# A change to a kernel

A Trainium2 kernel in raw Bass. Each change is traced through the code before it is run; then its result is given, and at the end why.

## The inputs

From the reference program:

~~~python
D_MODEL = 1024
BATCH = 1
SEQ = 256
DEPTH = 1
N_BRANCH = 4
BRANCH_W = D_MODEL // 4
HEAD_DIM = 64
POOL_WINDOWS = (2, 4, 8, 16)
POOL_GROUP = BRANCH_W // len(POOL_WINDOWS)
FOX_HEADS = BRANCH_W // HEAD_DIM
DSA_HEADS = BRANCH_W // HEAD_DIM
IDX_HEADS = 4
IDX_DIM = 64
DSA_TOPK = 256
CONV_W = 31
CONV_CH = BRANCH_W
N_GROUPS = 4
EXPERTS_PER_GROUP = 4
N_EXPERTS = N_GROUPS * EXPERTS_PER_GROUP
TOP_K_INNER = 2
D_FF_EXPERT = D_MODEL // 2
Q_BLOCK = 128
LN_EPS = 1e-5
NEG_INF = -1e30
DEEPNORM_ALPHA = (2.0 * DEPTH) ** 0.25
DEEPNORM_BETA = (8.0 * DEPTH) ** -0.25
SPLIT_SIZES = (
    BRANCH_W,
    FOX_HEADS * HEAD_DIM,
    FOX_HEADS * HEAD_DIM,
    FOX_HEADS * HEAD_DIM,
    FOX_HEADS,
    DSA_HEADS * HEAD_DIM,
    HEAD_DIM,
    HEAD_DIM,
    IDX_HEADS * IDX_DIM,
    IDX_DIM,
    IDX_HEADS,
    2 * CONV_CH,
    N_BRANCH * D_MODEL,
)
P_TOTAL = sum(SPLIT_SIZES)
kernel_name = "hybrid_pool_fox_dsa_conv_hmoe_deepnorm"
def setup_inputs(seed: int = 0) -> dict:
    key = jax.random.key(seed)
    ks = jax.random.split(key, 32)
    L, D = DEPTH, D_MODEL
    f32 = jnp.float32
    nrm = lambda k, shape, s: (jax.random.normal(k, shape, f32) * s)
    return {
        "x": nrm(ks[0], (BATCH, SEQ, D), 1.0),
        "ln_in_g": 1.0 + nrm(ks[1], (D,), 0.05),
        "ln_in_b": nrm(ks[2], (D,), 0.05),
        "w_in": nrm(ks[3], (L, D, P_TOTAL), D ** -0.5),
        "b_forget": 3.0 + nrm(ks[4], (L, FOX_HEADS), 0.5),
        "b_gate": nrm(ks[5], (L, N_BRANCH * D), 0.1),
        "pool_w": nrm(ks[6], (L, len(POOL_WINDOWS), POOL_GROUP, POOL_GROUP), POOL_GROUP ** -0.5),
        "pool_scale": 1.0 + nrm(ks[7], (L, BRANCH_W), 0.1),
        "conv_dw": nrm(ks[8], (L, CONV_W, CONV_CH), CONV_W ** -0.5),
        "conv_b": nrm(ks[9], (L, CONV_CH), 0.02),
        "conv_ln_g": 1.0 + nrm(ks[10], (L, CONV_CH), 0.05),
        "conv_ln_b": nrm(ks[11], (L, CONV_CH), 0.05),
        "w_branch": nrm(ks[12], (L, N_BRANCH, BRANCH_W, D), BRANCH_W ** -0.5),
        "w_out": nrm(ks[13], (L, D, D), D ** -0.5 * DEEPNORM_BETA),
        "ln1_g": 1.0 + nrm(ks[14], (L, D), 0.05),
        "ln1_b": nrm(ks[15], (L, D), 0.05),
        "router_g": nrm(ks[16], (L, D, N_GROUPS), D ** -0.5),
        "router_g_b": nrm(ks[17], (L, N_GROUPS), 0.01),
        "router_e": nrm(ks[18], (L, D, N_EXPERTS), D ** -0.5),
        "router_e_b": nrm(ks[19], (L, N_EXPERTS), 0.01),
        "expert_w_gate": nrm(ks[20], (L, N_EXPERTS, D, D_FF_EXPERT), D ** -0.5),
        "expert_w_up": nrm(ks[21], (L, N_EXPERTS, D, D_FF_EXPERT), D ** -0.5),
        "expert_w_down": nrm(ks[22], (L, N_EXPERTS, D_FF_EXPERT, D), D_FF_EXPERT ** -0.5 * DEEPNORM_BETA),
        "ln2_g": 1.0 + nrm(ks[23], (L, D), 0.05),
        "ln2_b": nrm(ks[24], (L, D), 0.05),
    }
def setup_inputs(seed=0):
    import zlib
    import numpy as np
    out = dict(_drawn_inputs(seed))
    spreads = {}
    factors = {'b_forget': 37.096,
     'b_gate': 3.403,
     'conv_b': 5.38,
     'conv_ln_g': 3.383,
     'conv_ln_b': 5.323,
     'router_g_b': 24.32,
     'router_e_b': 24.201}
    for name, (base, spread) in spreads.items():
        noise = np.random.default_rng([zlib.crc32(name.encode()), seed]).standard_normal(out[name].shape)
        drawn = base * np.exp(spread * noise) if base else spread * noise
        out[name] = __import__('jax').numpy.asarray(drawn.astype(out[name].dtype))
    for name, factor in factors.items():
        out[name] = (out[name] * factor).astype(out[name].dtype)
    return out
~~~

## The kernel

This version passes the check below. Parts that the changes do not touch are left out, as marked.

~~~python
import concourse.bass as bass
from concourse import mybir
from contextlib import ExitStack
def hybrid_trunk_kernel(nc: bass.Bass, a: dict, out: bass.AP):
    F32 = mybir.dt.float32
    I32 = mybir.dt.int32
    ALU = mybir.AluOpType
    ACT = mybir.ActivationFunctionType
    AX = mybir.AxisListType
    P = 128
    T, D = a["x"].shape[1], a["x"].shape[2]
    TB = T // P
    KC = D // P
    HALF = 512
    BW = D // 4
    DH = 64
    NH = BW // DH
# ... lines 18 to 40 left out
    sizes = dict(pool=BW, fq=BW, fk=BW, fv=BW, ff=NH, dq=BW, dk=DH, dv=DH, iq=BW, ik=DH, iw=NH,
                 conv=2 * BW, gate=NB * D)
# ... lines 43 to 54 left out
    vec_src, ROW, at = [], {}, 0
    for name, src in (("ln_in_g", a["ln_in_g"].rearrange("(c p) -> c p", p=P)),
                      ("ln_in_b", a["ln_in_b"].rearrange("(c p) -> c p", p=P)),
# ... lines 58 to 64 left out
        ROW[name] = at
        vec_src.append((at, src))
        at += src.shape[0]
    NROW = at
    NIN = 2 * KC
    ctx = ExitStack()
    with ctx:
        def sb(name, shape, dt=F32):
            return ctx.enter_context(nc.sbuf_tensor(name, shape, dt))
        def sem(name):
            return ctx.enter_context(nc.semaphore(name))
# ... lines 76 to 98 left out
        hT = sb("hT", [P, KC, T])
        lnp = sb("lnp", [P, 2, D])
        work = sb("work", [P, TB, D])
        ln1p = sb("ln1p", [P, 2, D])
        hn = sb("hn", [P, TB, D])
        vrows = early(0, [P], NROW)
        NGATE = NB * KC
        grows = early(0, [P], NGATE)
        vcol = sb("vcol", [P, NROW + NGATE])
# ... lines 108 to 126 left out
        fv = early(1, [TB, BW])
        misc = sb("misc", [P, TB, DH + 2 * NH])
        wflat = work[:, :, :].rearrange("p a n -> p (a n)")
# ... lines 130 to 135 left out
        convT = hT[:, 2 * (NB - 1):2 * NB, :]
# ... lines 137 to 144 left out
        logit = [lflat[:, 2 * T:D].rearrange("p (h k) -> p h k", h=NH), early(3, [NH, T])]
        alibi = lflat[:, D:2 * D].rearrange("p (h k) -> p h k", h=NH)
# ... lines 147 to 149 left out
        mv = sb("mv", [P, TB, 6])
# ... lines 151 to 169 left out
        yhi = moe_rounded(D)
        ylo = moe_rounded(D)
# ... lines 172 to 175 left out
        h1lo = rounded[RING + 2][:, 0:TB * D].rearrange("p (t n) -> p t n", t=TB)
        h1hi = rounded[RING + 2][:, TB * D:2 * TB * D].rearrange("p (t n) -> p t n", t=TB)
        def by_rows(t):
            return work[:, t, :].rearrange("p (j q i) -> p j i q", i=4, q=P)
# ... lines 180 to 182 left out
        npass_i = sb("npass_i", [P, 1], I32)
        acc = hn
        bank = ctx.enter_context(nc.psum_tensor("bank", [P, 8, HALF], F32))
        def pair_bank(i):
            return bank[:, i:i + 2, :].rearrange("p a (j k) -> p (a j) k", j=2)
        s_x = [sem(f"x_loaded{t}") for t in range(TB)]
        s_vin = sem("ln_in_rows_loaded")
        s_vr = sem("other_vector_rows_loaded")
        s_bf = sem("forget_bias_loaded")
        s_small = sem("small_params_loaded")
        s_slot = [sem(f"slot{i}_loaded") for i in range(RING)]
        s_lnp = sem("ln_params_loaded")
        s_brlo = sem("branch_split")
        s_wbhi = sem("w_branch_quarter_rounded")
        s_wblo = [sem(f"w_branch{i}_quarter_rest_rounded") for i in range(2)]
        s_wohi = sem("w_out_quarter_rounded")
        s_wolo = sem("w_out_quarter_rest_rounded")
        s_mTlo = sem("merged_rest_rounded")
        s_const = sem("constants_built")
        s_ppad = sem("pool_rows_padded")
        s_idf = sem("identity_built")
        s_vT = sem("vector_rows_turned")
# ... lines 205 to 210 stand in the diff
        s_hTd = sem("hT_by_vector")
        s_hn = sem("hn_ready")
        UNITS = ["iq", "ikdk", "misc", "dq", "fq", "fk", "fv", "pool", "convb", "conva"]
        s_unit = sem("unit_projected")
        s_uout = {u: sem(f"{u}_out_of_psum") for u in UNITS}
        s_gate = sem("gate_projected")
        s_hThi = sem("hT_rounded")
        s_hTlo = sem("hT_rest_rounded")
        s_hi = sem("gate_quarter_rounded")
        s_lo = sem("gate_quarter_rest_rounded")
        s_whi = {u: sem(f"{u}_weights_quarter_rounded") for u in ("s_fox", "s_val", "s_conv")}
        s_wlo = {u: sem(f"{u}_weights_quarter_rest_rounded") for u in ("s_fox", "s_val", "s_conv")}
        s_gout = sem("gate_out_of_psum")
        s_gsig = [sem("first_half_gate_sigmoid_done"), sem("second_half_gate_sigmoid_done")]
        s_idx = sem("indexer_scores_in_psum")
        s_rel = sem("indexer_relu_done")
        s_relu_used = sem("indexer_relu_used")
        s_sel = sem("selection_done")
        s_ls = sem("log_sigmoid_steps")
        s_lsa = sem("log_sigmoid_by_scalar")
        s_lsb = sem("log_sigmoid_spread")
        s_cum = sem("cumulated_in_psum")
# ... lines 233 to 257 left out
        s_z1 = sem("layer1_normalised")
        s_zT = sem("layer1_turned")
# ... lines 260 to 335 left out
        IDXC, DSAC = BW + 2 * DH, BW + DH + 2 * NH
# ... lines 337 to 356 left out
        def _(sp):
            for t in range(TB):
                sp.dma_start(work[:, t, :], x_v[:, t, :]).then_inc(s_x[t], 16)
            d = slot("s_idx", IDXC)
            n = BW + DH
# ... lines 362 to 369 left out
            sp.dma_start(slot("s_fox"), w_in[:, :, col["fq"]:col["fq"] + 2 * BW]).then_inc(s_slot[2], 16)
            v = slot("s_val")
            sp.dma_start(v[:, :, 0:BW], w_in[:, :, col["pool"]:col["pool"] + BW]).then_inc(s_slot[3], 16)
            sp.dma_start(v[:, :, BW:2 * BW], w_in[:, :, col["fv"]:col["fv"] + BW]).then_inc(s_slot[3], 16)
            sp.dma_start(slot("s_conv"), w_in[:, :, col["conv"]:col["conv"] + 2 * BW])\
                .then_inc(s_slot[4], 16)
            for t in range(8):
                dq, n = divmod(t, NB)
                slot_free(sp, f"g{t}")
                c = col["gate"] + n * D + dq * HALF
# ... lines 380 to 403 left out
            def load_pairs(body, half, first):
                for n in range(first, BODY * 6):
# ... lines 406 to 420 left out
            sp.dma_start(out_v[:, 0, 0:HALF], work[:, 0, 0:HALF]).then_inc(s_out, 16)
            sp.wait_ge(s_fin, 3)
            sp.dma_start(out_v[:, 1, 0:HALF], work[:, 1, 0:HALF]).then_inc(s_out, 16)
            sp.wait_ge(s_out, 16 * 4)
        @block.gpsimd
        def _(pool):
# ... lines 427 to 445 left out
            link(pool.iota(disti[:, :], [[1, T]], base=1, channel_multiplier=0))
            for g, w in enumerate(WINDOWS):
                r = slice(DH * (g % 2), DH * (g % 2) + DH)
                link(pool.tensor_scalar(rcnt[r, g // 2, 0:PADP], disti[r, 0:PADP], float(w), None, ALU.min))
                link(pool.memset(rcnt[r, g // 2, PADP:T], 1.0 / w))
            link(pool.iota(disti[:, 0:CAP], [[1, CAP]], base=0, channel_multiplier=0))
            link(pool.tensor_copy(slot_no[:, :], disti[:, 0:CAP]))
            link(pool.iota(disti[:, 0:NG], [[-1, NG]], base=NG, channel_multiplier=0))
            link(pool.tensor_copy(desc4[:, :], disti[:, 0:NG]))
            pool.memset(hpad[:, :, 0:PADC], 0.0).then_inc(s_const, 1)
            def affine(t, dst, lnp, done):
                link(pool.tensor_tensor(dst[:, t, :], work[:, t, :], lnp[:, 0, :], ALU.mult))
                pool.tensor_tensor(dst[:, t, :], dst[:, t, :], lnp[:, 1, :], ALU.add).then_inc(done, 1)
            pw = a["pool_w"][0]
            for g in range(4):
                pool.dma_start(poolw[DH * (g % 2):DH * (g % 2) + DH, g // 2, :], pw[g]).then_inc(s_small, 16)
            pool.dma_start(rbias[:, 0:NG], a["router_g_b"][0].partition_broadcast(P)).then_inc(s_small, 16)
            pool.dma_start(rbias[:, NG:NG + NE], a["router_e_b"][0].partition_broadcast(P)).then_inc(s_small, 16)
            pool.dma_start(rw[:, :, 0:NG], a["router_g"][0].rearrange("(k p) n -> p k n", p=P)).then_inc(s_small, 16)
            pool.dma_start(rw[:, :, NG:NG + NE], a["router_e"][0].rearrange("(k p) n -> p k n", p=P))\
                .then_inc(s_small, 16)
            pool.wait_ge(s_lnp, 32)
# ... lines 468 to 474 stand in the diff
            pool.memset(pooled[1][:, :, 0:PADP], 0.0).then_inc(s_ppad, 1)
            for name in ("s_val", "s_conv"):
                for q in range(4):
                    c = slice(q * QUARTER, (q + 1) * QUARTER)
                    pool.wait_ge(s_whi[name], q + 1)
                    pool.tensor_tensor(rounded[SLOT[name]][:, c], ring[:, SLOT[name], c],
# ... lines 481 to 487 stand in the diff
            pool.memset(moe_r[:, moe_at[0] - 2 * D:moe_at[0]].bitcast(F32), 0.0).then_inc(m_ylo, 2)
        @block.scalar
        def _(act):
            nln = [0]
            def root(t):
                nln[0] += 1
# ... lines 494 to 500 stand in the diff
                                          bank[:, bk + 2 * t + k0 // (KC // 2), c * P:(c + 1) * P],
                                          ACT.Identity, bias=vcol[:, ROW[bias] + k:ROW[bias] + k + 1],
                                          scale=vcol[:, ROW[gain] + k:ROW[gain] + k + 1])
                last.then_inc(done, 1)
            for r, src in vec_src[:2]:
# ... lines 506 to 515 stand in the diff
            unit_bank = {u: 2 + i % 2 for i, u in enumerate(UNITS)}
            def unit(name):
                act.wait_ge(s_unit, UNITS.index(name) + 1)
                return bank[:, unit_bank[name], :].rearrange("p (c t) -> p c t", c=2)
            def relu(b):
                act.wait_ge(s_idx, b + 1)
                if b:
                    act.wait_ge(s_relu_used, b)
                n = (b + 1) * P
                act.activation(rel[:, :, 0:n], pair_bank(4)[:, :, 0:n], ACT.Relu).then_inc(s_rel, 1)
            u = unit("iq")
            act.activation(iqT[:, :, :], u, ACT.Copy).then_inc(s_uout["iq"], 1)
            u = unit("ikdk")
            for src, dst in ((slice(0, DH), ikT), (slice(DH, P), dkT)):
                for half in (slice(0, DH), slice(DH, P)):
# ... lines 531 to 537 stand in the diff
                    act.wait_ge(s_unit, used)
                loaded(act, name)
                for q in range(4):
                    c = slice(q * QUARTER, (q + 1) * QUARTER)
                    act.activation(rounded[ROUNDED_AT[name]][:, c], ring[:, SLOT[name], c], ACT.Copy)\
                        .then_inc(s_whi[name], 1)
            unit_rounded("s_fox")
            u = unit("misc")
            act.activation(misc[:, :, :], u[:, :, 0:DH + 2 * NH], ACT.Copy).then_inc(s_uout["misc"], 1)
            relu(0)
            act.wait_ge(s_ls, 1)
            act.activation(fs[:, 2], fs[:, 1], ACT.Exp, scale=-1.0).then_inc(s_lsa, 1)
            u = unit("dq")
            act.activation(dqT[:, :, :], u, ACT.Copy, scale=SCALE).then_inc(s_uout["dq"], 1)
            act.wait_ge(s_ls, 2)
            act.activation(fs[:, 4], fs[:, 3], ACT.Ln).then_inc(s_lsa, 1)
            relu(1)
            unit_rounded("s_val", 4)
            def tile_rounded(t):
                if t < 2:
                    act.wait_ge(s_unit, (8, 10)[t])
                else:
                    act.wait_ge(s_gate, 2 * (t - 1))
# ... lines 561 to 566 left out
            act.activation(fqT[:, :, :], u, ACT.Copy, scale=SCALE).then_inc(s_uout["fq"], 1)
# ... lines 568 to 572 left out
            def exps(i):
# ... lines 574 to 576 left out
                for hh in range(NH):
                    last = act.activation(logit[b][:, hh, 0:n], logit[b][:, hh, 0:n], ACT.Exp,
                                          bias=smx[:, i // TB, b, 0, hh:hh + 1],
# ... lines 580 to 582 left out
            def turned(kc):
# ... lines 584 to 595 left out
            def gate_out(t, b):
# ... lines 597 to 600 left out
                for c in (2 * b, 2 * b + 1):
                    r = NROW + n * KC + dq * 4 + c
                    last = act.activation(gated(4 * dq + c)[:, n, :], bank[:, b, c % 2 * T:(c % 2 + 1) * T],
                                          ACT.Sigmoid if dq else ACT.Identity, bias=vcol[:, r:r + 1])
# ... lines 605 to 620 left out
            turned(0)
            tile_rounded(2)
            gate_out(1, 0)
            turned(0)
            gate_out(1, 1)
            turned(1)
# ... lines 627 to 633 left out
            turned(0)
# ... lines 635 to 639 left out
            turned(0)
            tile_rounded(6)
            gate_out(5, 0)
            turned(1)
# ... lines 644 to 647 left out
            for q in range(2):
                r = slice(DH * q, DH * q + DH)
                for j in range(2):
                    c = ROW["pool_scale"] + j
                    last = act.activation(poolT[r, j, :], bank[r, 2 + q, j * T:(j + 1) * T],
                                          ACT.Copy, scale=vcol[r, c:c + 1])
# ... lines 654 to 673 left out
            for c in range(2):
                last = act.activation(convT[:, c, :], bank[:, 7, c * T:(c + 1) * T], ACT.Silu,
                                      bias=vcol[:, ROW["conv_ln_b"] + c:ROW["conv_ln_b"] + c + 1],
                                      scale=vcol[:, ROW["conv_ln_g"] + c:ROW["conv_ln_g"] + c + 1])
# ... lines 678 to 700 left out
            turned_rows(0, s_zT, 0, "ln1_g", "ln1_b", s_h1Ta)
            root(1)
            turned_rows(0, s_zT, 0, "ln1_g", "ln1_b", s_h1Ta, KC // 2)
            turned_rows(1, s_zT, 0, "ln1_g", "ln1_b", s_h1Ta)
# ... lines 705 to 707 left out
            for t in range(TB):
                act.activation(acc[:, t, :], work[:, t, :], ACT.Copy, scale=ALPHA).then_inc(m_acc, 1)
# ... lines 710 to 720 left out
            with act.Fori(0, act.snap(npass * (PAIRS // BODY))) as body:
                for j in range(BODY):
# ... lines 723 to 727 left out
                    act.wait_ge(m_g, it + 1)
                    act.activation(silu_g[:, :], bank[:, 0, :], ACT.Silu).then_inc(m_silu, 1)
                    act.wait_ge(m_hT, it + 1)
                    act.activation(hexT[:, :], bank[:, 4, :], ACT.Copy).then_inc(m_hTo, 1)
                    act.wait_ge(m_y0, it + 1)
                    act.activation(yhi[:, 0:HALF], bank[:, 5, :], ACT.Copy).then_inc(m_yhi, 1)
                    if j % 2:
                        act.wait_ge(m_xg, group * 4 + 5)
                        gathered(0).then_inc(m_xga, 1)
                    act.wait_ge(m_y, it + 1)
                    act.activation(yhi[:, HALF:D], bank[:, 6, :], ACT.Copy).then_inc(m_yhi, 1)
            root(0)
            root(1)
            for t in range(TB):
                act.wait_ge(s_fin, 2 * t + 2)
                act.dma_start(out_v[:, t, HALF:D], work[:, t, HALF:D]).then_inc(s_out, 16)
        @block.tensor
        def _(pe):
            def stay_warm(bk, n):
                for _ in range(n):
                    pe.transpose(bank[:, bk, 0:P], ident[:, :], ident[:, :])
            pe.wait_ge(s_idf, 1)
            stay_warm(7, 22)
            pe.wait_ge(s_vin, 32)
            pe.transpose(bank[:, 4, 0:NIN], vrows[0:NIN, :], ident[0:NIN, 0:NIN]).then_inc(s_vT, 1)
            def turn_rows(ready, bk, done):
                for t in range(TB):
                    pe.wait_ge(ready, t + 1)
                    for k in range(KC):
# ... lines 757 to 764 stand in the diff
                i = nunit[0]
                if i >= 2:
# ... lines 767 to 779 stand in the diff
                for t in range(TB):
                    for k in range(KC):
                        last = pe.matmul(o[:, t, 0:width], hT[:, k, t * P:(t + 1) * P],
                                         w[:, k, c0:c0 + width], start=(k == 0), stop=(k == KC - 1))
                last.then_inc(s_unit, 1)
            PRODUCTS = ((0, 0), (0, 1), (1, 0))
            def weight_parts(name):
                return [rounded_slot(ROUNDED_AT[name]), rounded_slot(SLOT[name])]
            def by_channel_parts(w, c0, rest=None):
                o = start_unit()
                for c in range(BW // P):
                    for k in range(KC):
                        if rest and c == 0 and k % 2 == 0:
                            pe.wait_ge(rest, k // 2 + 1)
                        for hpart, wpart in PRODUCTS:
                            last = pe.matmul(o[:, c, :], w[wpart][:, k, c0 + c * P:c0 + (c + 1) * P],
                                             hT_part[hpart][:, k, :], start=(k == 0 and hpart == wpart),
                                             stop=(k == KC - 1 and hpart == 1))
                last.then_inc(s_unit, 1)
            def by_token_parts(w, c0, rest):
                o = start_unit()
                for t in range(TB):
                    for k in range(KC):
                        if t == 0 and k % 2 == 0:
                            pe.wait_ge(rest, k // 2 + 1)
                        for hpart, wpart in PRODUCTS:
                            last = pe.matmul(o[:, t, :], hT_part[hpart][:, k, t * P:(t + 1) * P],
                                             w[wpart][:, k, c0:c0 + BW], start=(k == 0 and hpart == wpart),
                                             stop=(k == KC - 1 and hpart == 1))
                last.then_inc(s_unit, 1)
            def scores(qT, kT, shared, b, done):
                n = (b + 1) * P
                o = pair_bank(4)
                for j in range(2):
                    for par in range(2):
                        r = slice(DH * par, DH * par + DH)
                        k = kT[r, 0:n] if shared else kT[r, j, 0:n]
# ... lines 817 to 828 stand in the diff
            by_token(w, BW, DH + 2 * NH)
            pe.wait_ge(s_uout["iq"], 1)
            pe.wait_ge(s_uout["ikdk"], 1)
            scores(iqT, ikT, True, 0, s_idx)
            by_channel(w, 0, BW)
            pe.wait_ge(s_rel, 1)
            scores(iqT, ikT, True, 1, s_idx)
            pe.wait_ge(s_hTlo, 1)
            w = weight_parts("s_fox")
            by_channel_parts(w, 0, s_wlo["s_fox"])
            by_channel_parts(w, BW)
            pe.wait_ge(s_vr, 16 * (len(vec_src) - 1))
            pe.transpose(bank[:, 7, 0:NROW], vrows[:, :], ident[0:NROW, 0:NROW])
            pe.transpose(bank[:, 7, NROW:NROW + NGATE], grows[:, :], ident[0:NGATE, 0:NGATE]).then_inc(s_vT, 1)
            pe.wait_ge(s_lsb, 2)
            pe.wait_ge(s_const, 1)
            o = pair_bank(0)
            for hh in range(NH):
                h = 2 * (hh % 2) + hh // 2
                pe.matmul(o[:, hh, :], lsb[:, 0, h, :], tri[:, P:P + T], start=True, stop=False)
                pe.matmul(o[:, hh, :], lsb[:, 1, h, :], tri[:, 0:T], start=False, stop=True)
            pe.matmul(bank[:, 6, 0:NH], tri[:, P:2 * P], fs[:, 5, 0, :], start=True, stop=True)
            pe.matmul(bank[:, 6, NH:2 * NH], tri[:, 2 * P:3 * P], fs[:, 5, 0, :], start=True, stop=False)
# ... lines 852 to 854 left out
            by_token_parts(w, BW, s_wlo["s_val"])
# ... lines 856 to 863 left out
            by_channel_parts(w, BW, s_wlo["s_conv"])
# ... lines 865 to 990 left out
                            last = pe.matmul(o, w[wpart][:, 2 * n + kc, c % 4 * P:(c % 4 + 1) * P],
                                             br_part[bpart][:, n, kc, :], start=(kc == 0 and bpart == wpart),
                                             stop=(kc == 1 and wpart == 1))
                last.then_inc(s_up, 1)
            def out_part(c, t):
                for j in range(2):
                    w = [rounded_slot(i) for i in WO_PART[j]]
                    pe.wait_ge(s_mTlo, c + 1)
                    pe.wait_ge(s_wolo, c // 2 * 2 + j + 1)
                    for mpart, wpart in PRODUCTS:
                        last = pe.matmul(bank[:, 4 + 2 * t + j, :], merged_part(c, mpart)[:, t * P:(t + 1) * P],
                                         w[wpart][:, c, :], start=(c == 0 and mpart == wpart),
                                         stop=(c == KC - 1 and mpart == 1))
                    if c == KC - 1:
                        last.then_inc(s_o, 1)
                if (c, t) == (3, 1):
                    last.then_inc(s_ohalf, 1)
            for c in range(KC):
                up(c)
            for c in range(4):
                for t in range(TB):
                    out_part(c, t)
            for t in range(TB):
                for c in range(4, KC):
                    out_part(c, t)
            turn_rows(s_z1, 0, s_zT)
            for t in range(TB):
                pe.wait_ge(s_h1Ta, t + 2)
                if t:
                    pe.wait_ge(s_h1Td, 1)
                for k in range(KC):
                    last = pe.matmul(bank[0:NG + NE, 4 + t, 0:P], rw[:, k, :], hT[:, k, t * P:(t + 1) * P],
                                     start=(k == 0), stop=(k == KC - 1))
                last.then_inc(s_rtT, 1)
            for t in range(TB):
                pe.wait_ge(s_rtTo, t + 1)
                last = pe.transpose(bank[:, 6, t * 32:t * 32 + NG + NE], lgT[0:NG + NE, t * P:(t + 1) * P],
                                    ident[0:NG + NE, 0:NG + NE])
            last.then_inc(s_rt, 1)
            stay_warm(7, 24)
            pe.wait_ge(s_mask, 1)
            mask = rt[:, 12, :, :]
            o = bank[:, 1, 0:TB * NE]
            pe.matmul(o[:, 0:TB * NE], tri[:, P:2 * P], mask.rearrange("p t e -> p (t e)"),
                      start=True, stop=False)
            pe.matmul(o[:, NE:2 * NE], tri[:, 2 * P:3 * P], mask[:, 0, :], start=False, stop=True)\
                .then_inc(s_rank, 1)
            pe.matmul(bank[:, 7, 0:NE], tri[:, 2 * P:3 * P], mask[:, 0, :], start=True, stop=False)
            pe.matmul(bank[:, 7, 0:NE], tri[:, 2 * P:3 * P], mask[:, 1, :], start=False, stop=True)\
                .then_inc(s_tot, 1)
            def gather(b):
                for k in (2 * b, 2 * b + 1):
# ... lines 1043 to 1063 left out
            with pe.Fori(0, pe.snap(npass * (PAIRS // BODY))) as body:
                for j in range(BODY):
# ... lines 1066 to 1116 left out
                    def down(half, part):
                        w = weights(4 + part)
                        for f in (2 * part, 2 * part + 1):
                            for e in range(2):
                                last = pe.matmul(bank[CAP * e:CAP * e + CAP, 5 + half, :],
                                                 hexT[:, f * P + CAP * e:f * P + CAP * e + CAP],
                                                 w[:, e, f % 2 * D + half * HALF:f % 2 * D + (half + 1) * HALF],
# ... lines 1124 to 1143 left out
        def _(dve):
            n = [0]
            def chain(ins):
                n[0] += 1
                ins.then_inc(s_dch, 1)
                return n[0]
            def link(ins):
                dve.wait_ge(s_dch, chain(ins))
            nln = [0]
            def half_stats(t, src, i):
                link(dve.bn_stats(stats[:, t, i, :], src))
            def row_var(t, parts):
                link(dve.bn_aggr(mv[:, t, 0:2], stats[:, t, 0:parts, :]))
                dve.tensor_scalar(mv[:, t, 2:3], mv[:, t, 1:2], EPS, None, ALU.add).then_inc(s_var, 1)
            def row_stats(t, src, width):
                parts = (width + HALF - 1) // HALF
                for i in range(parts):
                    w = width // parts
                    last = dve.bn_stats(stats[:, t, i, :], src[:, i * w:(i + 1) * w])
                link(last)
                row_var(t, parts)
            def inverse_std(t):
                nln[0] += 1
                dve.wait_ge(s_std, nln[0])
# ... lines 1168 to 1184 stand in the diff
                                             bank[:, bk + 2 * t + 1, c * P:(c + 1) * P],
# ... lines 1186 to 1193 stand in the diff
                c = slice(q * QUARTER, (q + 1) * QUARTER)
                dve.wait_ge(s_whi["s_fox"], q + 1)
                dve.tensor_tensor(rounded[SLOT["s_fox"]][:, c], ring[:, SLOT["s_fox"], c],
                                  rounded[ROUNDED_AT["s_fox"]][:, c], ALU.subtract)\
                    .then_inc(s_wlo["s_fox"], 1)
            dve.wait_ge(s_uout["misc"], 1)
            dve.wait_ge(s_bf, 16)
            link(dve.tensor_tensor(fs[:, 0], misc[:, :, DH + NH:DH + 2 * NH],
                                   bforget[:, :].unsqueeze(1).broadcast_to([P, TB, NH]), ALU.add))
            link(dve.tensor_scalar(fs[:, 1], fs[:, 0], -1.0, None, ALU.mult))
            dve.tensor_tensor(fs[:, 1], fs[:, 0], fs[:, 1], ALU.max).then_inc(s_ls, 1)
            dve.wait_ge(s_lsa, 1)
            dve.tensor_scalar(fs[:, 3], fs[:, 2], 1.0, None, ALU.add).then_inc(s_ls, 1)
            def index_score(b):
                m = (b + 1) * P
                dve.wait_ge(s_rel, b + 1)
                for h in range(NH):
                    hh = 2 * (h % 2) + h // 2
                    w = misc[:, b, DH + h:DH + h + 1]
                    if h == 0:
                        ins = dve.tensor_scalar(score[b][:, :], rel[:, hh, 0:m], w, None, ALU.mult)
                    else:
                        ins = dve.scalar_tensor_tensor(out=score[b][:, :], in0=rel[:, hh, 0:m], scalar=w,
                                                       in1=score[b][:, :], op0=ALU.mult, op1=ALU.add)
                    link(ins)
                dve.tensor_tensor(score[b][:, :], score[b][:, :], causal[:, T - m:T], ALU.add)\
                    .then_inc(s_relu_used, 1)
                dve.wait_ge(s_relu_used, b + 1)
            def select(b):
# ... lines 1223 to 1226 left out
                link(dve.tensor_scalar(s, s, TAKEN / 2, NEG, ALU.is_gt, ALU.mult))
                link(dve.tensor_tensor(s, s, causal[:, T - (b + 1) * P:T], ALU.add))
# ... lines 1229 to 1245 left out
            dve.tensor_copy(vcol[:, NIN:NROW + NGATE], bank[:, 7, NIN:NROW + NGATE]).then_inc(s_vcol, 1)
            dve.wait_ge(s_cum, 1)
            dve.tensor_copy(cq[:, :, :], bank[:, 6, 0:TB * NH].rearrange("p (t h) -> p t h", t=TB))
            dve.scalar_tensor_tensor(out=fbias0[:, :, :], in0=pair_bank(0)[:, :, 0:P], scalar=-1.0,
                                     in1=causal[:, P:T].unsqueeze(1).broadcast_to([P, NH, P]),
                                     op0=ALU.mult, op1=ALU.add)
            dve.scalar_tensor_tensor(out=fbias1[:, :, :], in0=pair_bank(0), scalar=-1.0,
                                     in1=causal[:, :].unsqueeze(1).broadcast_to([P, NH, T]),
                                     op0=ALU.mult, op1=ALU.add).then_inc(s_cumo, 1)
# ... lines 1255 to 1259 left out
            def probs(i):
# ... lines 1261 to 1264 left out
                for hh in range(NH):
                    last = dve.tensor_scalar(logit[b][:, hh, :], logit[b][:, hh, :], s[:, 2, hh:hh + 1],
                                             None, ALU.mult)
                last.then_inc(s_prob, 1)
            def fox(b):
# ... lines 1270 to 1272 left out
                for hh in range(NH):
                    h = 2 * (hh % 2) + hh // 2
                    last = dve.scalar_tensor_tensor(out=logit[b][:, hh, :], in0=pair_bank(4)[:, hh, 0:m],
                                                    scalar=cq[:, b, h:h + 1], in1=fb[:, hh, :],
                                                    op0=ALU.add, op1=ALU.add)
                link(last)
                negmax(b)
            def dsa(b):
                m = (b + 1) * P
                for hh in range(NH):
                    h = 2 * (hh % 2) + hh // 2
                    last = dve.scalar_tensor_tensor(out=alibi[:, hh, 0:m], in0=dist[:, T - m:T],
                                                    scalar=-SLOPES[h], in1=score[b][:, :],
                                                    op0=ALU.mult, op1=ALU.add)
# ... lines 1287 to 1289 left out
                link(dve.tensor_tensor(logit[b][:, :, :], pair_bank(4)[:, :, 0:m], alibi[:, :, 0:m], ALU.add))
                negmax(TB + b)
            done = [0, 0]
            def tap(taps):
                for j in taps:
                    for c in range(2):
                        w = vcol[:, ROW["conv_dw"] + 2 * j + c:ROW["conv_dw"] + 2 * j + c + 1]
                        src = hpad[:, c, j:j + T]
                        if j == 0:
                            b = ROW["conv_b"] + c
                            ins = dve.tensor_scalar(convy[:, c, :], src, w, vcol[:, b:b + 1], ALU.mult, ALU.add)
                        else:
                            dve.wait_ge(s_dch, done[c])
                            ins = dve.scalar_tensor_tensor(out=convy[:, c, :], in0=src, scalar=w,
                                                           in1=convy[:, c, :], op0=ALU.mult, op1=ALU.add)
                        if j == CONV_W - 1 and c == 1:
                            ins.then_inc(s_conv, 1)
                        else:
                            done[c] = chain(ins)
# ... lines 1309 to 1321 left out
            dve.tensor_tensor(hpad[:, :, PADC:PADC + T], bank[:, 3, :].rearrange("p (c t) -> p c t", c=2),
                              glu[:, :, :], ALU.mult).then_inc(s_uout["conva"], 1)
# ... lines 1324 to 1346 left out
            for g, w in enumerate(WINDOWS):
                dst = pooled[g % 2]
                j0 = g // 2
                link(dve.tensor_tensor(dst[:, j0:2, PADP:], src[:, j0:2, PADP:],
                                       src[:, j0:2, PADP - w // 2:PADP + T - w // 2], ALU.add))
                r = slice(DH * (g % 2), DH * (g % 2) + DH)
                link(dve.tensor_tensor(pmean[r, g // 2, :], dst[r, g // 2, PADP:], rcnt[r, g // 2, :], ALU.mult))
# ... lines 1354 to 1364 left out
            for t in range(TB):
                row_stats(t, bank[:, 6, t * T:(t + 1) * T], BW)
            for t in range(TB):
                inverse_std(t)
            for t in range(TB):
                last = normalise(t, bank[:, 6, t * T:(t + 1) * T], glu[:, t, :])
# ... lines 1371 to 1389 left out
            for c in range(KC):
# ... lines 1391 to 1395 left out
                dve.tensor_tensor(g, bank[:, at:at + 2, :].rearrange("p a (n t) -> p (a n) t", n=2), g,
                                  ALU.mult).then_inc(s_mixp, 1)
# ... lines 1398 to 1400 left out
                link(dve.tensor_tensor(g[:, 0:2], g[:, 0:2], g[:, 2:4], ALU.add))
                dve.tensor_tensor(g[:, 0], g[:, 0], g[:, 1], ALU.add).then_inc(s_mix, 1)
# ... lines 1403 to 1411 left out
            def residual(t, j):
                dve.wait_ge(s_o, 2 * t + j + 1)
                c = slice(j * HALF, (j + 1) * HALF)
                link(dve.scalar_tensor_tensor(out=work[:, t, c], in0=hn[:, t, c], scalar=ALPHA,
                                              in1=bank[:, 4 + 2 * t + j, :], op0=ALU.mult, op1=ALU.add))
            for t in range(TB):
                for j in range(2):
                    residual(t, j)
                    half_stats(t, work[:, t, j * HALF:(j + 1) * HALF], j)
                row_var(t, 2)
                inverse_std(t)
                normalise(t, work[:, t, :], work[:, t, :]).then_inc(s_z1, 1)
            turned_rows(1, s_zT, 0, "ln1_g", "ln1_b", s_h1Td)
# ... lines 1425 to 1435 left out
            link(dve.tensor_tensor(lg, bank[:, 6, 0:TB * 32].rearrange("p (t n) -> p t n", t=TB)[:, :, 0:NG + NE],
                                   rbias[:, :].unsqueeze(1).broadcast_to([P, TB, NG + NE]), ALU.add))
# ... lines 1438 to 1441 left out
            def first_max(v, val, hot, s):
                link(dve.tensor_reduce(val, v, AX.X, ALU.max))
                link(dve.tensor_tensor(s, v, val.unsqueeze(2).broadcast_to([P, rows, EPG]), ALU.is_equal))
                link(dve.tensor_tensor(s, s, order, ALU.mult))
# ... lines 1446 to 1454 left out
            link(dve.scalar_tensor_tensor(out=v2, in0=hot1, scalar=TAKEN, in1=v1, op0=ALU.mult, op1=ALU.add))
# ... lines 1456 to 1458 left out
            link(dve.tensor_tensor(chosen, hot1, hot2, ALU.add))
            dve.tensor_tensor(R[12].rearrange("p t (g j) -> p t g j", g=NG), hotg4, by_group(chosen),
                              ALU.mult).then_inc(s_mask, 1)
# ... lines 1462 to 1468 left out
            link(dve.tensor_tensor(R[14], ranks, R[12], ALU.mult))
# ... lines 1470 to 1479 left out
            def pass_ranks(q):
                for t in range(TB):
                    last = dve.tensor_scalar(rankp[:, q * GROUPS:(q + 1) * GROUPS, t, :],
                                             R[14][:, t].rearrange("p (i e) -> p i e", e=4),
                                             -1.0 - CAP * q, None, ALU.add)
# ... lines 1485 to 1493 left out
            link(dve.tensor_reduce(npass_f[:, PASSES:PASSES + 1], npass_f[:, 0:PASSES], AX.X, ALU.add))
# ... lines 1495 to 1497 left out
            link(dve.tensor_reduce(R[10][:, :, 0], R[8][:, :, 0:NG], AX.X, ALU.add))
            link(dve.tensor_scalar(R[10][:, :, 1:NR], e2, 1.0, None, ALU.add))
            link(dve.reciprocal(R[10][:, :, 0:NR], R[10][:, :, 0:NR]))
            link(dve.tensor_tensor(R[9][:, :, 0:NG], R[10][:, :, 1:NR],
                                   R[10][:, :, 0:1].broadcast_to([P, TB, NG]), ALU.mult))
            link(dve.tensor_tensor(R[9][:, :, NG:2 * NG], R[9][:, :, 0:NG], e2, ALU.mult))
            for hot, c in ((hot1, 0), (hot2, NG)):
                link(dve.tensor_tensor(by_group(hot), by_group(hot), R[9][:, :, c:c + NG].unsqueeze(3)
                                       .broadcast_to([P, TB, NG, EPG]), ALU.mult))
            link(dve.tensor_tensor(by_group(hot1), by_group(hot1), by_group(hot2), ALU.add))
            link(dve.tensor_tensor(R[13].rearrange("p t (g j) -> p t g j", g=NG), hotg4, by_group(hot1),
                                   ALU.mult))
# ... lines 1510 to 1525 left out
            def merged(i):
                half, t = divmod(i, 2)
                o = acc[:, t, half * HALF:(half + 1) * HALF]
                return dve.tensor_tensor(o, o, bank[:, MERGED_IN[i], :], ALU.add)
            dve.wait_ge(s_np, 1)
            npass = dve.value_load(npass_i[0:1, 0:1], min_val=1, max_val=PASSES)
            with dve.Fori(0, dve.snap(npass * (PAIRS // BODY))) as body:
                for j in range(BODY):
# ... lines 1534 to 1547 left out
                    dve.scalar_tensor_tensor(out=hexp[:, :], in0=silu_g[:, :], scalar=wslot[:, 0:1],
                                             in1=bank[:, 1, :], op0=ALU.mult, op1=ALU.mult).then_inc(m_h, 1)
# ... lines 1550 to 1573 left out
            def scaled(t, c):
                link(dve.scalar_tensor_tensor(out=work[:, t, c], in0=acc[:, t, c], scalar=mv[:, t, 0:1],
                                              in1=ln1p[:, 0, c], op0=ALU.subtract, op1=ALU.mult))
                dve.scalar_tensor_tensor(out=work[:, t, c], in0=work[:, t, c], scalar=mv[:, t, 4:5],
                                         in1=ln1p[:, 1, c], op0=ALU.mult, op1=ALU.add).then_inc(s_fin, 1)
            for t in range(TB):
                inverse_std(t)
                scaled(t, slice(0, HALF))
                scaled(t, slice(HALF, D))
_INS = ["x", "ln_in_g", "ln_in_b", "w_in", "b_forget", "b_gate", "pool_w", "pool_scale", "conv_dw", "conv_b",
# ... lines 1584 to 1602 left out
~~~

## The check

Each version is built for the chip and then run in the instruction-level simulator with its race detector on. The run must end, and the outputs must be finite and agree with the reference within bounds. A version can fail by a data race, a semaphore race, a deadlock, NaN or inf, wrong values, a read of memory that it has not written, or a refusal by the build. The simulator fills memory that was never written with NaN and refuses most reads of bytes that still belong to an earlier tile. The race detector takes semaphore waits and drains, with what follows from them, as order. Queue order serves between TensorE's matmuls and transposes, except in the row-tile case below; on another engine it does not order a compute instruction's write after an earlier compute instruction's read, whatever the distance. It also counts as data races, when nothing orders them, two engines on one PSUM bank and 32-partition quadrant, reads included; two matmuls from different row tiles of one tiling mode into one bank and quadrant; and two Pool instructions in which different Q7 cores both read or both write the same 16 partitions, the cores being counted from each operand's start partition. A wait on an engine's compute instruction covers its earlier compute instructions. Most reads of SBUF or PSUM bytes last written under another tensor's name are refused, padding included.

## Change 1, to the kernel above

~~~diff
--- before.py
+++ after.py
@@ -205,6 +205,7 @@
         s_vcol = sem("vector_columns_ready")
         s_var = sem("row_variance_ready")
         s_std = sem("row_std_ready")
+        s_shift = sem("first_rows_shift_ready")
         s_z = sem("x_normalised")
         s_xT = sem("x_turned")
         s_hTa = sem("hT_by_scalar")
@@ -468,7 +469,7 @@
             for t in range(TB):
                 pool.wait_ge(s_z, t + 1)
                 affine(t, hn, lnp, s_hn)
-            pool.wait_ge(s_xT, TB)
+            pool.wait_ge(s_xT, 2 * TB)
             pool.wait_ge(s_hn, TB)
             pool.memset(poolv[:, :, 0:PADP], 0.0)
             pool.memset(pooled[0][:, :, 0:PADP], 0.0)
@@ -481,7 +482,7 @@
                                        rounded[ROUNDED_AT[name]][:, c], ALU.subtract).then_inc(s_wlo[name], 1)
             pool.wait_ge(s_lnp, 64)
             for t in range(TB):
-                pool.wait_ge(s_zT, t + 1)
+                pool.wait_ge(s_zT, 2 * t + 2)
                 affine(t, work, ln1p, s_h1)
             pool.wait_ge(m_disp, 1)
             pool.memset(comb[:, 1, :].bitcast(F32), 0.0).then_inc(m_zero, 1)
@@ -494,7 +495,7 @@
                 act.wait_ge(s_var, nln[0])
                 act.activation(mv[:, t, 3:4], mv[:, t, 2:3], ACT.Sqrt).then_inc(s_std, 1)
             def turned_rows(t, turned, bk, gain, bias, done, k0=0):
-                act.wait_ge(turned, t + 1)
+                act.wait_ge(turned, 2 * t + 2)
                 for k in range(k0, k0 + KC // 2):
                     c = k - k0
                     last = act.activation(hT[:, k, t * P:(t + 1) * P],
@@ -506,10 +507,17 @@
                 act.dma_start(vrows[r:r + src.shape[0], :], src).then_inc(s_vin, 16)
             act.dma_start(bforget[:, :], a["b_forget"][0].partition_broadcast(P)).then_inc(s_bf, 16)
             root(0)
+            act.wait_ge(s_shift, 1)
+            act.activation(work[:, 0, :], work[:, 0, :], ACT.Identity, bias=mv[:, 0, 5:6], scale=mv[:, 0, 4:5])\
+                .then_inc(s_z, 1)
             root(1)
             act.wait_ge(s_vcol, 1)
             for t in range(TB):
-                turned_rows(t, s_xT, 0, "ln_in_g", "ln_in_b", s_hTa)
+                act.wait_ge(s_xT, 2 * t + 1)
+                for k in range(KC // 2):
+                    act.activation(hT[:, k, t * P:(t + 1) * P], bank[:, 2 * t, k * P:(k + 1) * P], ACT.Identity,
+                                   bias=vcol[:, ROW["ln_in_b"] + k:ROW["ln_in_b"] + k + 1],
+                                   scale=vcol[:, ROW["ln_in_g"] + k:ROW["ln_in_g"] + k + 1]).then_inc(s_hTa, 1)
             loaded(act, "s_idx")
             act.dma_start(lnp[:, 0, :], a["ln_in_g"].partition_broadcast(P)).then_inc(s_lnp, 16)
             act.dma_start(lnp[:, 1, :], a["ln_in_b"].partition_broadcast(P)).then_inc(s_lnp, 16)
@@ -531,7 +539,7 @@
                     last = act.activation(dst[half, :], u[src, 0, :], ACT.Copy)
             last.then_inc(s_uout["ikdk"], 1)
             act.wait_ge(s_unit, 2)
-            act.wait_ge(s_hTd, TB)
+            act.wait_ge(s_hTd, TB * KC // 2)
             act.activation(hT_part[0], hT[:, :, :], ACT.Copy).then_inc(s_hThi, 1)
             def unit_rounded(name, used=None):
                 if used:
@@ -757,8 +765,9 @@
                         c = k % (KC // 2)
                         last = pe.transpose(bank[:, bk + 2 * t + k // (KC // 2), c * P:(c + 1) * P],
                                             work[:, t, k * P:(k + 1) * P], ident[:, :])
-                    last.then_inc(done, 1)
-            stay_warm(7, 18)
+                        if c == KC // 2 - 1:
+                            last.then_inc(done, 1)
+            stay_warm(7, 10)
             turn_rows(s_z, 0, s_xT)
             nunit = [0]
             def start_unit():
@@ -767,13 +776,16 @@
                     pe.wait_ge(s_uout[UNITS[i - 2]], 1)
                 nunit[0] += 1
                 return bank[:, 2 + i % 2, :].rearrange("p (c t) -> p c t", c=2)
-            def by_channel(w, c0, width):
+            def by_channel(w, c0, width, first=False):
                 o = start_unit()
                 m = min(P, width)
                 for c in range((width + P - 1) // P):
-                    for k in range(KC):
+                    for i in range(KC):
+                        k = i // 2 + KC // 2 * (i % 2)
+                        if first and c == 0:
+                            pe.wait_ge(s_hTd if i % 2 else s_hTa, KC // 2 + i // 2 + 1)
                         last = pe.matmul(o[0:m, c, :], w[:, k, c0 + c * P:c0 + c * P + m], hT[:, k, :],
-                                         start=(k == 0), stop=(k == KC - 1))
+                                         start=(i == 0), stop=(i == KC - 1))
                 last.then_inc(s_unit, 1)
             def by_token(w, c0, width):
                 o = start_unit()
@@ -817,12 +829,9 @@
                         last = pe.matmul(o[:, 2 * par + j, 0:n], qT[r, j, b * P:(b + 1) * P], k,
                                          start=True, stop=True)
                 last.then_inc(done, 1)
-            stay_warm(7, 20)
-            pe.wait_ge(s_hTa, TB)
-            pe.wait_ge(s_hTd, TB)
             loaded(pe, "s_idx")
             w = slot("s_idx", IDXC)
-            by_channel(w, 0, BW)
+            by_channel(w, 0, BW, True)
             by_channel(w, BW, 2 * DH)
             loaded(pe, "s_dsa")
             w = slot("s_dsa", DSAC)
@@ -1168,17 +1177,28 @@
                 link(dve.reciprocal(mv[:, t, 4:5], mv[:, t, 3:4]))
             def normalise(t, src, dst):
                 return dve.tensor_scalar(dst, src, mv[:, t, 0:1], mv[:, t, 4:5], ALU.subtract, ALU.mult)
-            for t in range(TB):
-                dve.wait_ge(s_x[t], 16)
-                row_stats(t, work[:, t, :], D)
-            for t in range(TB):
-                inverse_std(t)
-                normalise(t, work[:, t, :], work[:, t, :]).then_inc(s_z, 1)
+            dve.wait_ge(s_x[0], 16)
+            row_stats(0, work[:, 0, :], D)
+            inverse_std(0)
+            dve.scalar_tensor_tensor(out=mv[:, 0, 5:6], in0=mv[:, 0, 0:1], scalar=-1.0, in1=mv[:, 0, 4:5],
+                                     op0=ALU.mult, op1=ALU.mult).then_inc(s_shift, 1)
+            dve.wait_ge(s_x[1], 16)
+            row_stats(1, work[:, 1, :], D)
             dve.wait_ge(s_vT, 1)
             dve.tensor_copy(vcol[:, 0:NIN], bank[:, 4, 0:NIN]).then_inc(s_vcol, 1)
+            inverse_std(1)
+            normalise(1, work[:, 1, :], work[:, 1, :]).then_inc(s_z, 1)
             dve.wait_ge(s_vcol, 1)
+            for t in range(TB):
+                dve.wait_ge(s_xT, 2 * t + 2)
+                for k in range(KC // 2, KC):
+                    c = k - KC // 2
+                    dve.tensor_scalar(hT[:, k, t * P:(t + 1) * P], bank[:, 2 * t + 1, c * P:(c + 1) * P],
+                                      vcol[:, ROW["ln_in_g"] + k:ROW["ln_in_g"] + k + 1],
+                                      vcol[:, ROW["ln_in_b"] + k:ROW["ln_in_b"] + k + 1], ALU.mult, ALU.add)\
+                        .then_inc(s_hTd, 1)
             def turned_rows(t, turned, bk, gain, bias, done):
-                dve.wait_ge(turned, t + 1)
+                dve.wait_ge(turned, 2 * t + 2)
                 for k in range(KC // 2, KC):
                     c = k - KC // 2
                     last = dve.tensor_scalar(hT[:, k, t * P:(t + 1) * P],
@@ -1186,8 +1206,6 @@
                                              vcol[:, ROW[gain] + k:ROW[gain] + k + 1],
                                              vcol[:, ROW[bias] + k:ROW[bias] + k + 1], ALU.mult, ALU.add)
                 last.then_inc(done, 1)
-            for t in range(TB):
-                turned_rows(t, s_xT, 0, "ln_in_g", "ln_in_b", s_hTd)
             dve.wait_ge(s_hThi, 1)
             dve.tensor_tensor(hT_part[1], hT[:, :, :], hT_part[0], ALU.subtract).then_inc(s_hTlo, 1)
             for q in range(4):
~~~

### Trace

1. The diff in order:
- New semaphore `s_shift`.
- Pool: the `s_xT` wait goes from TB (2) to 2*TB (4), and the `s_zT` waits become 2t+2.
- ACT `turned_rows` waits for 2t+2.
- ACT: after `root(0)`, `work[:, 0, :]` is normalised in place with bias `mv[:, 0, 5:6]` and scale `mv[:, 0, 4:5]`, incrementing `s_z`. A new loop writes `hT` k 0..3 from bank 2t, with one `s_hTa` increment each.
- ACT `s_hTd` wait becomes TB*KC//2 = 8.
- PE `turn_rows`: two increments per row tile; warm-up goes from 18 to 10.
- PE `by_channel`: order k = 0,4,1,5,2,6,3,7, with waits per matmul when `first`.
- PE: 20 warm transposes and the two full waits before the first unit are removed.
- DVE: reordered prologue, a shift computed into `mv[:, 0, 5:6]`, and a loop writing `hT` k 4..7 from bank 2t+1 with one `s_hTd` increment each. The old `turned_rows` calls go.

2. Does the new prologue deadlock? DVE waits for `s_x[0]`, raises `s_var` to 1, and waits for `s_std` 1. ACT `root(0)` supplies that. DVE raises `s_shift`, then does row 1 and raises `s_var` to 2. ACT runs its Identity after `s_shift` 1, then `root(1)` after `s_var` 2. DVE meanwhile waits for `s_vT`, which PE raises after `s_vin` 32; both of those DMAs are issued by ACT before `root(0)`. `s_vcol` reaches 1, `inverse_std(1)` gets `s_std` 2, and `s_z` reaches 2. No cycle is seen.

3. Who writes the new operands? `mv` is `[P, TB, 6]`, so column 5 is in bounds. `scalar_tensor_tensor` reads columns 0 and 4, both written by instructions under `link`, so each is complete before the read. It gives -mean/std. ACT computes func(scale*in+bias), hence (x-mean)/std, the same value `normalise` gives. The `[128,1]` pointer operands are legal on ACT by the Trainium skill's ScalarE page. ACT overwrites `work[:, 0, :]` after `s_shift`, which follows the linked `bn_stats` reads and the DVE wait for the load. Closed.

4. `s_z` is now raised by ACT and by DVE. Can DVE's increment meet `s_z >= 1` first? DVE's `normalise(1, ...)` stands behind `inverse_std(1)`, with `dve.wait_ge(s_std, 2)`. That value comes from `root(1)`, which ACT issues after the Identity; a wait on an engine's compute instruction covers its earlier compute instructions. So 1 is always row 0 and 2 is row 1. Closed by the `s_std` wait.

5. `turn_rows(s_z, 0, s_xT)` in numbers: t=0 writes bank 0 (k 0..3), `s_xT` 1, then bank 1, `s_xT` 2; t=1 writes bank 2, `s_xT` 3, then bank 3, `s_xT` 4. ACT waits for 1 for bank 0 and 3 for bank 2. DVE waits for 2 for bank 1 and 4 for bank 3. While ACT reads bank 0, PE is in bank 1 or beyond, a different bank. These reads agree with the writers.

6. Layer-1 use: `turn_rows(s_z1, 0, s_zT)` raises `s_zT` twice per tile. The printed waits in Pool, ACT and DVE all use 2t+2, that is 2 and 4. The totals match. `s_hTd` totals 2*4 = 8, and `act.wait_ge(s_hTd, 8)` agrees.

7. Does the first unit read finished `hT`? `hT[:, k, :]` spans both token tiles. At i=0, k=0: `s_hTa >= 5`; the fifth increment is t=1, k=0. At i=1, k=4: `s_hTd >= 5`, t=1, k=4. Middle trip i=4, k=2: `s_hTa >= 7`, t=1, k=2. Last i=7, k=7: `s_hTd >= 8`. For c=1 all are already met. The operand reads are closed, and the flags move correctly to i==0 and i==KC-1.

8. Does the first unit write a bank that is still being read? `start_unit` with `nunit[0]` = 0 skips the `s_uout` wait, since `if i >= 2` fails, and returns `bank[:, 2 + i % 2, :]`, that is bank 2. ACT's `unit_bank` for "iq" is also 2. ACT's t=1 trip reads `bank[:, 2 * t, k * P:(k + 1) * P]`: bank 2, columns 0:128, 128:256, 256:384, 384:512 for k = 0..3.

9. At `s_hTa` = 5 only the first of those four reads is known to be complete. The first matmul then writes `o[0:128, 0, :]`, bank 2 columns 0:256, all four quadrants. ACT's k=1 read of columns 128:256 is guarded by nothing against it: the bytes overlap, and even the k=2 and k=3 reads share bank and quadrants. The matmul at i=1 needs only `s_hTd` 5, which tells of DVE's bank 3 read. The waits for `s_hTa` 6, 7 and 8 stand behind the first write.

10. Could another wait cover it? The removed `pe.wait_ge(s_hTa, TB)` formerly covered both whole ACT tiles, hence all bank 2 reads. What remains ahead of the unit is `loaded(pe, "s_idx")`. Its body is left out, but its name and the printed SP stream point to weight-slot loads, and SP issues those loads with no printed wait for `s_hTa`. Nor could waiting for `s_hTd` 5 help: DVE t=1 depends on `s_xT` 4, which PE raises without ACT's bank 2 reads. The Trainium skill's PSUM page says that TensorE writing and ScalarE reading one bank and quadrant at once collide, whichever columns they touch.

11. Does bank 3 have the same problem? The second unit (i=1) starts after `s_hTd` 8, when DVE has finished both tiles, so bank 3 is free. Bank 4 was read by DVE's `vcol` copy before any `s_hTd` increment, so the later `scores` are ordered after it. Only bank 2 is open.

12. Forecast: values, counts and progress hold. The new early start leaves the first "iq" matmul unordered with ACT's remaining reads of bank 2, a missing edge on every schedule, and the typical timing puts them side by side because PE starts right after the fifth `s_hTa` increment. The race detector should report it as a data race, before any effect on output values is judged.

Verdict before the run: it fails with a data race (chance of passing: 4 in 100).

### Result

The version failed with a data race.

~~~text
PsumBankConflict: PSUM bank conflict (core 0): PE WRITE(bank) and the earlier Activation READ(bank) both use PSUM bank 2, partitions 0-31, and nothing orders them: the earlier instruction is Activation instruction #14 and engine PE is only synchronized with Activation instructions through #11.
Prior Instruction I-555 : ACT Activation out=[dt.float32@hT_set+896:[[2048, 128], [1, 128]]] in=[dt.float32@bank_set+1408:[[4096, 128], [1, 128]], dt.float32@vcol_set+11:[[134, 128], [1, 1]], dt.float32@vcol_set+3:[[134, 128], [1, 1]], 0] func=ActivationFunctionType.Identity  update:S[hT_by_scalar]++1
Current Instruction I-1000 :  PE Matmult wait:S[hT_by_scalar]>=5 out=[dt.float32@bank_set+1024:[[4096, 128], [1, 256]]] in=[dt.float32@hT_set:[[2048, 128], [1, 256]], dt.float32@ring_set:[[32768, 128], [1, 128]]] start_tensor_calc=True stop_tensor_calc=False tile_size=(128, 128) tile_position=(0, 0) 
~~~

## Trying a fix

Step 9 found it: I-1000, waiting only for `hT_by_scalar` 5 (Activation #11), writes bank 2 while I-555 (#14), the k=3 read, is unordered. Bank 0's four reads end at `s_hTa` 4, so placing "iq" there orders them without giving up the change's per-chunk waits.

~~~diff
--- before.py
+++ after.py
@@ -522,5 +522,5 @@
             act.dma_start(lnp[:, 0, :], a["ln_in_g"].partition_broadcast(P)).then_inc(s_lnp, 16)
             act.dma_start(lnp[:, 1, :], a["ln_in_b"].partition_broadcast(P)).then_inc(s_lnp, 16)
-            unit_bank = {u: 2 + i % 2 for i, u in enumerate(UNITS)}
+            unit_bank = {u: 2 + i % 2 if i else 0 for i, u in enumerate(UNITS)}
             def unit(name):
                 act.wait_ge(s_unit, UNITS.index(name) + 1)
@@ -776,5 +776,5 @@
                     pe.wait_ge(s_uout[UNITS[i - 2]], 1)
                 nunit[0] += 1
-                return bank[:, 2 + i % 2, :].rearrange("p (c t) -> p c t", c=2)
+                return bank[:, 2 + i % 2 if i else 0, :].rearrange("p (c t) -> p c t", c=2)
             def by_channel(w, c0, width, first=False):
                 o = start_unit()
~~~

At `s_hTa` 5 ACT's bank 0 reads are complete. "ikdk" takes bank 3 after `s_hTd` 8; "misc" takes bank 2 after `s_uout["iq"]`, which follows every ACT turn read. Later `pair_bank(0)` writes also stand behind that wait. PE and ACT agree on the new bank and no count changes. The remaining risk is an omitted line that uses bank 0 or assumes "iq" in bank 2, or a second hidden race; both seem unlikely. Chance of passing: 90 in 100.

The patched version passed the check.

The run confirms that the check finds no fault with "iq" in bank 0; the patched version was not run on a chip. The patch cures the fault: the wait for `s_hTa` 5 already follows ACT's four bank 0 reads, so no order is added. It gives up no printed part of the change. Its two hunks were run only together, and no other printed place needs mending. That omitted lines suit the new bank was a guess, which the forecast marked as a risk.

## Why change 1 failed

A TensorE write must be ordered against each ScalarE read of the same PSUM bank and quadrant, whichever columns each touches; here the write had to come after ACT's reads. The rule comes from the message and from the Trainium skill's PSUM page, which reports the overlap as a hardware error with wrong read data. Before the change, `pe.wait_ge(s_hTa, TB)` gave that order. On a chip the run would go wrong if they overlap; the k=1 read also shares columns 128 to 255 with the write.

The trace in hindsight. The deciding steps are 8 and 9, which hold: the unit's bank, and the reads that its first wait leaves open. Step 10 rested on left-out lines for `loaded` and the slot loads; the failing run settles that nothing there orders ACT's last read of the bank.

The counts in steps 5 to 7 recompute: `s_xT` to 4, `s_hTd` to 8, first matmul waits 5 and 5. The patched version keeps those counts, the two engines raising `s_z` and the order of k, and it passed, which settles steps 2, 4 and 6 for this check. It also leaves "ikdk" in bank 3, as step 11 allows. The "same value" of step 3 holds in exact arithmetic; in fp32 the two forms can round differently, and the check's bounds accepted the result.

To carry over. When a wait for a whole group of reads is split into per-item waits in front of a consumer, check also what the old wait protected in the consumer's output: the PSUM bank it writes may be one whose remaining readers the first partial count does not cover.
